# A change to a kernel

A Trainium2 kernel in Tile for eight cores. Each change is traced through the code before it is run; then its result is given, and at the end why.

## The inputs

From the reference program:

~~~python
D_MODEL = 2048
BATCH = 1
SEQ = 256
DEPTH = 1
N_MIXERS = 3
EPS = 1e-6
PLE_DIM = 256
D_FF = -(-8 * D_MODEL // (3 * 256)) * 256
SB_HEAD_DIM = 128
SB_HEADS = D_MODEL // SB_HEAD_DIM
Q_BLOCK = 128
S5_GROUP = 16
S5_GROUPS = D_MODEL // S5_GROUP
S5_STATE = 64
S5_CHUNK = 128
ML_HEADS = 8
ML_QK_DIM = D_MODEL // ML_HEADS // 2
ML_V_DIM = D_MODEL // ML_HEADS
ML_NQK = ML_HEADS * ML_QK_DIM
ML_IN = 2 * ML_NQK + 2 * D_MODEL + 2 * ML_HEADS
ML_CHUNK = 128
N_SB = (DEPTH + 2) // N_MIXERS
N_S5 = (DEPTH + 1) // N_MIXERS
N_ML = DEPTH // N_MIXERS
kernel_name = "hybrid_sb_s5_mlstm_trunk"
_drawn_inputs = setup_float32
def setup_float32(seed: int = 0) -> dict:
    key = jax.random.key(0)
    ks = iter(jax.random.split(key, 40))
    def nrm(shape, scale):
        return jax.random.normal(next(ks), shape, jnp.float32) * scale
    D = D_MODEL
    G, P, GS = S5_GROUPS, S5_STATE, S5_GROUP
    n_idx = jnp.arange(P, dtype=jnp.float32)
    f_bias = jnp.linspace(3.0, 6.0, ML_HEADS, dtype=jnp.float32)
    return {
        "x": nrm((BATCH, SEQ, D), 1.0),
        "p": nrm((DEPTH, BATCH, SEQ, PLE_DIM), 1.0),
        "norm_mix": 1.0 + nrm((DEPTH, D), 0.02),
        "norm_ffn": 1.0 + nrm((DEPTH, D), 0.02),
        "sb_w_in": nrm((N_SB, D, 3 * D), D ** -0.5),
        "sb_q_gain": 1.0 + nrm((N_SB, SB_HEAD_DIM), 0.02),
        "sb_k_gain": 1.0 + nrm((N_SB, SB_HEAD_DIM), 0.02),
        "sb_w_out": nrm((N_SB, D, D), D ** -0.5),
        "s5_w_in": nrm((N_S5, D, D), D ** -0.5),
        "s5_lam_re": -0.5 * jnp.exp(nrm((N_S5, G, P), 0.05)),
        "s5_lam_im": math.pi * n_idx + nrm((N_S5, G, P), 0.05),
        "s5_log_dt": jax.random.uniform(next(ks), (N_S5, G), jnp.float32, math.log(1e-3), math.log(1e-1)),
        "s5_b_re": nrm((N_S5, G, P, GS), (2 * GS) ** -0.5),
        "s5_b_im": nrm((N_S5, G, P, GS), (2 * GS) ** -0.5),
        "s5_c_re": nrm((N_S5, G, GS, P), (2 * P) ** -0.5),
        "s5_c_im": nrm((N_S5, G, GS, P), (2 * P) ** -0.5),
        "s5_d": nrm((N_S5, G, GS), 1.0),
        "s5_w_glu": nrm((N_S5, D, D), D ** -0.5),
        "s5_w_out": nrm((N_S5, D, D), D ** -0.5),
        "ml_w_in": nrm((N_ML, D, ML_IN), D ** -0.5),
        "ml_gate_bias": jnp.concatenate([jnp.zeros((ML_HEADS,), jnp.float32), f_bias])[None, :] + nrm((N_ML, 2 * ML_HEADS), 0.1),
        "ml_head_gain": 1.0 + nrm((N_ML, ML_HEADS, ML_V_DIM), 0.02),
        "ml_w_out": nrm((N_ML, D, D), D ** -0.5),
        "ffn_w_gate": nrm((DEPTH, D, D_FF), D ** -0.5),
        "ffn_w_up": nrm((DEPTH, D, D_FF), D ** -0.5),
        "ffn_w_down": nrm((DEPTH, D_FF, D), D_FF ** -0.5),
        "ple_norm": 1.0 + nrm((DEPTH, D), 0.02),
        "ple_w_gate": nrm((DEPTH, D, D), D ** -0.5),
        "ple_w_proj": nrm((DEPTH, PLE_DIM, D), PLE_DIM ** -0.5),
    }
def setup_float32(seed=0):
    import zlib
    import numpy as np
    out = dict(_drawn_inputs(seed))
    spreads = {}
    factors = {'norm_mix': 4.145, 'norm_ffn': 4.869, 'sb_q_gain': 8.0, 'sb_k_gain': 8.0, 'ple_norm': 8.0}
    for name, (base, spread) in spreads.items():
        noise = np.random.default_rng([zlib.crc32(name.encode()), seed]).standard_normal(out[name].shape)
        drawn = base * np.exp(spread * noise) if base else spread * noise
        out[name] = __import__('jax').numpy.asarray(drawn.astype(out[name].dtype))
    for name, factor in factors.items():
        out[name] = (out[name] * factor).astype(out[name].dtype)
    return out
def setup_inputs():
    return {k: jnp.asarray(v).astype(jnp.bfloat16) for k, v in setup_float32(0).items()}
~~~

## The kernel

This version passes the check below.

~~~python
import concourse.bass as bass
from concourse import mybir
BF = mybir.dt.bfloat16
F32 = mybir.dt.float32
ACT = mybir.ActivationFunctionType
OP = mybir.AluOpType
C8 = ("core_a", "core_b", "hbm")
P = 128
EPS = 1e-6
FF = 704
NEG = -1.0e30
def input_shard_spec():
    return {
        "norm_ffn": (None, C8),
        "ple_norm": (None, C8),
        "sb_w_out": (None, None, C8),
        "ffn_w_gate": (None, None, C8),
        "ffn_w_up": (None, None, C8),
        "ffn_w_down": (None, None, C8),
        "ple_w_gate": (None, None, C8),
        "ple_w_proj": (None, None, C8),
    }
def kernel(tc, ins, outs):
    nc = tc.nc
    with (
        tc.sbuf_pool(name="sb", bufs=1) as sb,
        tc.sbuf_pool(name="wk", bufs=2) as wk,
        tc.psum_pool(name="pt", bufs=1) as pt,
        tc.psum_pool(name="pm", bufs=7) as pm,
    ):
        build(tc, nc, ins, outs[0], sb, wk, pt, pm)
def build(tc, nc, ins, out, sb, wk, pt, pm):
    V, S, G, T, Q = nc.vector, nc.scalar, nc.gpsimd, nc.tensor, nc.sync
    ET = mybir.EngineType
    def bc(ap, n):
        return ap.unsqueeze(2).to_broadcast([ap.shape[0], ap.shape[1], n])
    x = ins["x"][0]
    xt2 = sb.tile([P, 2, 2048], BF, name="xt2", tag="w8")
    xt = [xt2[:, t, :] for t in range(2)]
    gn = sb.tile([16, P], BF, name="gn")
    gn2 = sb.tile([6, P], BF, name="gn2")
    xo = sb.tile([P, 2, 256], BF, name="xo")
    pin = sb.tile([P, 2, 256], BF, name="pin")
    for t in range(2):
        for h in range(2):
            Q.dma_start(out=xt[t][:, h * 1024 : (h + 1) * 1024], in_=x[t * P : (t + 1) * P, h * 1024 : (h + 1) * 1024])
    S.preload_act_table_set("natural_log_exp_and_others")
    S.dma_start(out=gn[:], in_=ins["norm_mix"][0].rearrange("(c p) -> c p", p=P))
    pid = Q.partition_id()
    off = pid * 256
    win = ins["sb_w_in"][0].rearrange("(c p) n -> p c n", p=P)
    wqkv = []
    for i, nm in enumerate(("wq", "wk_", "wv")):
        w = sb.tile([P, 16, 256], BF, name=nm, tag=f"w3_{i}")
        wqkv.append(w)
        for j in range(4):
            Q.dma_start(out=w[:, j * 4 : j * 4 + 4, :], in_=win[:, j * 4 : j * 4 + 4, bass.ds(off + 2048 * i, 256)])
        if i == 0:
            Q.dma_start(out=gn2[0:2, :], in_=ins["norm_ffn"][0].rearrange("(c p) -> c p", p=P))
            Q.dma_start(out=gn2[2:4, :], in_=ins["ple_norm"][0].rearrange("(c p) -> c p", p=P))
            Q.dma_start(out=gn2[4:5, :], in_=ins["sb_q_gain"][:, :])
            Q.dma_start(out=gn2[5:6, :], in_=ins["sb_k_gain"][:, :])
    Q.dma_start(out=xo[:], in_=x.rearrange("(t p) n -> p t n", p=P)[:, :, bass.ds(off, 256)])
    wo = sb.tile([P, 16, 256], BF, name="wo")
    wod = ins["sb_w_out"][0].rearrange("(c p) n -> p c n", p=P)
    for k in range(0, 16, 4):
        Q.dma_start(out=wo[:, k : k + 4], in_=wod[:, k : k + 4])
    gd = ins["ffn_w_gate"][0].rearrange("(c p) n -> p c n", p=P)
    ud = ins["ffn_w_up"][0].rearrange("(c p) n -> p c n", p=P)
    dd = ins["ffn_w_down"][0].rearrange("(r q) n -> q r n", q=FF)
    wgu0 = sb.tile([P, 2, 16, 256], BF, name="wgu0")
    wgu1 = sb.tile([P, 16, 2, 448], BF, name="wgu1")
    wpp = sb.tile([P, 2, 256], BF, name="wpp")
    HJ = [(j * P, min(P, FF - j * P)) for j in range(6)]
    wd = []
    pieces = []
    for i, src in enumerate((gd, ud)):
        for k in range(0, 16, 4):
            pieces.append((wgu0[:, i, k : k + 4], src[:, k : k + 4, 0:256]))
    for i, src in enumerate((gd, ud)):
        for k in range(0, 16, 3):
            e = min(16, k + 3)
            pieces.append((wgu1[:, k:e, i, :], src[:, k:e, 256:704]))
    pieces.append((pin[:], ins["p"][:].flatten_outer_dims().rearrange("(t p) n -> p t n", p=P)))
    pieces.append((wpp[:], ins["ple_w_proj"][0].rearrange("(c p) n -> p c n", p=P)))
    paced = []
    def late_tiles():
        for j, (o, n) in enumerate(HJ):
            if j % 2 == 0:
                w2 = sb.tile([P, 2, 8, 256], BF, name=f"wd{j}", tag=f"w3_{j // 2}")
            w = w2[:, j % 2]
            if j < 5:
                for r in range(0, 8, 4):
                    pieces.append((w[:, r : r + 4], dd[o : o + n, r : r + 4]))
            else:
                d2 = dd[o : o + n].rearrange("q (r b) n -> b q r n", b=2)
                for b in range(2):
                    pieces.append((w[b * 64 : b * 64 + 64, 0:4], d2[b]))
            wd.append(w)
        wpg = sb.tile([P, 16, 256], BF, name="wpg", tag="w8")
        src = ins["ple_w_gate"][0].rearrange("(c p) n -> p c n", p=P)
        for k in range(0, 16, 4):
            pieces.append((wpg[:, k : k + 4], src[:, k : k + 4]))
        return wpg
    def dep(d, on):
        tc.add_manual_dep(d.ins, on.ins.name, mybir.DependencyInfo(mybir.DependencyClass.Sync, mybir.DependencyReason.DATA), reason="pace")
    def load(n, gate=None):
        for i in range(n):
            o, s_ = pieces.pop(0)
            d = Q.dma_start(out=o, in_=s_)
            if gate is not None:
                dep(d, gate)
            elif len(paced) >= 4:
                dep(d, paced[-4])
            paced.append(d)
    ident = sb.tile([P, P], BF, name="ident")
    ones = sb.tile([P, P], BF, name="ones")
    ntri = sb.tile([P, P], BF, name="ntri")
    nones = sb.tile([P, P], BF, name="nones")
    msk = sb.tile([P, 2, P], BF, name="msk")
    on8 = sb.tile([8, P], F32, name="on8")
    zz = sb.tile([P, 512], BF, name="zz")
    mhalf = sb.tile([P, 1], F32, name="mhalf")
    V.memset(zz[:], 0.0)
    V.memset(ones[:], 1.0)
    V.memset(nones[:], -1.0)
    V.memset(msk[:], NEG)
    V.memset(on8[:], 1.0)
    V.memset(mhalf[:], -0.5)
    epst = sb.tile([P, 1], F32, name="epst")
    V.memset(epst[:], EPS)
    G.affine_select(out=ident[:], in_=ones[:], pattern=[[-1, P]], compare_op=OP.is_equal, fill=0.0, base=0, channel_multiplier=1)
    G.affine_select(out=ntri[:], in_=nones[:], pattern=[[-1, P]], compare_op=OP.is_gt, fill=0.0, base=0, channel_multiplier=1)
    G.affine_select(out=msk[:], in_=msk[:], pattern=[[0, 2], [-1, P]], compare_op=OP.is_ge, fill=0.0, base=0, channel_multiplier=1)
    def two(shape, dt, nm):
        return [sb.tile(shape, dt, name=f"{nm}{t}") for t in range(2)]
    mo, eo = two([P, 256], BF, "mo"), two([P, 8, 256], BF, "eo")
    m1, e1 = two([P, 256], BF, "m1"), sb.tile([P, 2, 8, 256], BF, name="e1")
    s1, es1 = two([1, P], F32, "s1"), two([8, P], F32, "es1")
    mh = [sb.tile([n, 2, P], BF, name=f"mh{i}") for i, n in enumerate((P, P, P, P, P, 64))]
    eh = [sb.tile([P, 8 if i < 5 else 9, 2, P], BF, name=f"eh{i}") for i in range(6)]
    m2, e2 = two([P, 256], BF, "m2"), two([P, 8, 256], BF, "e2")
    s2, es2 = two([P, 1], F32, "s2"), two([P, 8, 1], F32, "es2")
    mf, ef = two([P, 256], BF, "mf"), two([P, 8, 256], BF, "ef")
    allb = [b[:] for l in (eo, es1, eh, e2, es2, ef, [e1]) for b in l]
    with (
        tc.collective(replica_groups=[list(range(8))], shared_outs=allb, sems=len(allb) + 3) as cc,
        tc.manual_schedule(engines={ET.PE, ET.Activation, ET.DVE, ET.Pool, ET.SP}),
    ):
        semi = iter(cc.sems)
        def send(dst, src, pat="R p f -> S p R f"):
            s = next(semi)
            n = cc.remote_dma_broadcast_einops(dst, src, remote_sem=s, repeat=pat)
            cc.wait_inc(s, n, acquire=[dst])
        def warm(n, w=512):
            ps = pt.tile([P, 512], F32, name="warm", tag="tp")
            for i in range(n):
                T.matmul(ps[:, 0:w], zz[:, 0:P], zz[:, 0:w], start=True, stop=True)
        def bank(nm):
            return pm.tile([P, 512], F32, name=nm, tag="mm")
        warm(7)
        hT = sb.tile([P, 16, 256], BF, name="hT", tag="hT")
        em = sb.tile([P, 2], F32, name="em")
        r0 = sb.tile([P, 2], F32, name="r0")
        ssx = sb.tile([P, 2], F32, name="ssx")
        dem = sb.tile([P, 2, P], BF, name="dem")
        sqx = sb.tile([P, 2048], BF, name="sqx", tag="sqx")
        gT = sb.tile([P, 22], F32, name="gT")
        gqk = sb.tile([P, 1], F32, name="gqk")
        def gains(src, o, n):
            pg = pt.tile([P, 1024], BF, name="pg", tag="tp")
            T.transpose(pg[:, 0:n], src[:], ident[0:n, 0:n])
            V.tensor_copy(gT[:, o : o + n], pg[:, 0:n])
        def xsq(t):
            S.activation(out=sqx[:], in_=xt[t], func=ACT.Square, accum_out=ssx[:, t : t + 1])
        mx = sb.tile([P, 2], F32, name="mx")
        def xt_mm(t, hf):
            ps = pm.tile([P, 8, P], BF, name="psx", tag="mm")
            for c in range(8):
                k = hf * 8 + c
                T.transpose(ps[:, c, :], xt[t][:, k * P : (k + 1) * P], ident[:])
            return ps
        def xt_out(t, hf, ps, n):
            V.tensor_tensor(out=hT[:, hf * 8 : hf * 8 + n, t * P : (t + 1) * P], in0=ps[:, 0:n], in1=bc(gT[:, hf * 8 : hf * 8 + n], P), op=OP.mult)
            for c in range(n, 8):
                k = hf * 8 + c
                S.mul(out=hT[:, k, t * P : (t + 1) * P], in_=ps[:, c, :], mul=gT[:, k : k + 1])
        def xstat(t):
            V.tensor_scalar(out=mx[:, t : t + 1], in0=ssx[:, t : t + 1], scalar1=1.0 / 2048, scalar2=EPS, op0=OP.mult, op1=OP.add)
            V.tensor_scalar(out=em[:, t : t + 1], in0=mx[:, t : t + 1], scalar1=EPS, scalar2=None, op0=OP.mult)
            V.tensor_scalar(out=dem[:, t, :], in0=ident[:], scalar1=em[:, t : t + 1], scalar2=None, op0=OP.mult)
        def xrow(t):
            S.activation(out=r0[:, t : t + 1], in_=mx[:, t : t + 1], func=ACT.Ln)
            S.activation(out=r0[:, t : t + 1], in_=r0[:, t : t + 1], func=ACT.Exp, scale=-0.5)
        ps = xt_mm(0, 0)
        gains(gn, 0, 16)
        xt_out(0, 0, ps, 5)
        xt_out(0, 1, xt_mm(0, 1), 5)
        xsq(0)
        ps2 = [xt_mm(1, 0), xt_mm(1, 1)]
        for hf in range(2):
            xt_out(1, hf, ps2[hf], 8)
        xstat(0)
        qkT = sb.tile([P, 2, 2, 2, P], F32, name="qkT", tag="sqx")
        qT, kT = qkT[:, 0], qkT[:, 1]
        sqq = sb.tile([P, 2, 2, P], BF, name="sqq")
        sqk = sb.tile([P, 2, 2, P], BF, name="sqk")
        fq = sb.tile([P, 2, 2, P], F32, name="fq")
        fk = sb.tile([P, 2, 2, P], F32, name="fk")
        vn = [sb.tile([P, 256], BF, name=f"vn{t}") for t in range(2)]
        ISQ = float(P) ** -0.5
        pq, pk, pv, pfq, pfk = [[None, None] for i in range(5)]
        def b2(nm):
            return bank(nm)[:, 0:256].rearrange("p (h q) -> p h q", h=2)
        def projT(i, t, k0=0, k1=16):
            p_ = (pq, pk)[i]
            if k0 == 0:
                p_[t] = b2(f"pqk{i}{t}")
            for k in range(k0, k1):
                for h in range(2):
                    T.matmul(p_[t][:, h, :], wqkv[i][:, k, h * P : (h + 1) * P], hT[:, k, t * P : (t + 1) * P], start=(k == 0 and h == 0), stop=(k == 15 and h == 1))
        def sq_(i, t):
            S.activation(out=(sqq, sqk)[i][:, t], in_=(pq, pk)[i][t], func=ACT.Square, scale=ISQ)
        def fmm(i, t):
            pf = (pfq, pfk)[i]
            pf[t] = b2(f"pf{i}{t}")
            T.matmul(pf[t], ones[:], dem[:, t].unsqueeze(1).to_broadcast([P, 2, P]), start=True, stop=False)
            T.matmul(pf[t], ones[:], (sqq, sqk)[i][:, t], start=False, stop=True)
        def fact(i, t):
            f = (fq, fk)[i][:, t]
            S.activation(out=f, in_=(pfq, pfk)[i][t], func=ACT.Ln)
            S.activation(out=f, in_=f, func=ACT.Exp, scale=-0.5)
            if i == 0:
                V.scalar_tensor_tensor(out=qT[:, t], in0=pq[t], scalar=gqk[:, 0:1], in1=f, op0=OP.mult, op1=OP.mult)
            else:
                V.tensor_tensor(out=kT[:, t], in0=pk[t], in1=f, op=OP.mult)
        zu = [None] * 3
        def scores(u):
            zu[u] = bank(f"z{u}")[:, 0:256]
            if u == 0:
                for h in range(2):
                    T.matmul(zu[0][:, h * P : (h + 1) * P], kT[:, 0, h], qT[:, 0, h], start=(h == 0), stop=False)
                T.matmul(zu[0], ident[:], msk[:].rearrange("p h q -> p (h q)"), start=False, stop=True)
            else:
                h = u - 1
                for kb in range(2):
                    T.matmul(zu[u][:, kb * P : (kb + 1) * P], kT[:, kb, h], qT[:, 1, h], start=(kb == 0), stop=False)
                T.matmul(zu[u][:, P:256], ident[:], msk[:, 0, :], start=False, stop=True)
        def projv(t, k0=0, k1=16):
            if k0 == 0:
                pv[t] = bank(f"pv{t}")[:, 0:256]
            for k in range(k0, k1):
                T.matmul(pv[t], hT[:, k, t * P : (t + 1) * P], wqkv[2][:, k, :], start=(k == 0), stop=(k == 15))
        def vnorm(t):
            V.tensor_scalar(out=vn[t][:], in0=pv[t], scalar1=r0[:, t : t + 1], scalar2=None, op0=OP.mult)
        ab = [sb.tile([P, 256], F32, name=f"ab{u}") for u in range(3)]
        sp = [sb.tile([P, 256], BF, name=f"sp{u}") for u in range(3)]
        av = [sb.tile([P, 256], BF, name=f"av{u}") for u in range(3)]
        xT = [sb.tile([P, 2, P], F32, name=f"xT{t}") for t in range(2)]
        xTg = [sb.tile([P, 2, P], F32, name=f"xTg{t}") for t in range(2)]
        ppb = [sb.tile([P, 256], F32, name=f"ppb{t}") for t in range(2)]
        def own_x():
            ps = pt.tile([P, 8, P], BF, name="pxo", tag="tp")
            for t in range(2):
                for c in range(2):
                    T.transpose(ps[:, t * 2 + c, :], xo[:, t, c * P : (c + 1) * P], ident[:])
            for t in range(2):
                S.copy(out=xT[t][:], in_=ps[:, t * 2 : t * 2 + 2, :])
        def xgain(t):
            G.tensor_tensor(out=xTg[t][:], in0=xT[t][:], in1=bc(gT[:, 16:18], P), op=OP.mult)
        def abs_(u):
            S.activation(out=ab[u][:], in_=zu[u], func=ACT.Abs)
        def exp_(u):
            S.activation(out=ab[u][:], in_=ab[u][:], func=ACT.Exp, scale=-1.0)
        def ln_(u):
            S.activation(out=ab[u][:], in_=ab[u][:], func=ACT.Ln, bias=1.0)
        def sp_(u):
            V.scalar_tensor_tensor(out=sp[u][:], in0=zu[u], scalar=0.0, in1=ab[u][:], op0=OP.max, op1=OP.add)
            V.scalar_tensor_tensor(out=ab[u][:], in0=zu[u], scalar=0.0, in1=ab[u][:], op0=OP.min, op1=OP.subtract)
        def cum(u):
            cm = bank(f"cm{u}")[:, 0:256]
            if u == 0:
                T.matmul(cm, ntri[:], sp[0][:], start=True, stop=True)
            else:
                T.matmul(cm, ntri[:], sp[u][:], start=True, stop=False)
                T.matmul(cm[:, 0:P], nones[:], sp[u][:, P:256], start=False, stop=True)
            return cm
        def add_(u, cm):
            V.tensor_tensor(out=ab[u][:], in0=ab[u][:], in1=cm, op=OP.add)
            S.activation(out=av[u][:], in_=ab[u][:], func=ACT.Exp)
        def pout(t, po):
            d = V.tensor_copy(mo[t][:], po[:, 0:256])
            send(eo[t][:], mo[t][:])
            return d
        x1 = [sb.tile([P, 2, P], F32, name=f"x1{t}") for t in range(2)]
        rb = sb.tile([P, 2, P], F32, name="rb")
        pwo = [None, None]
        def wout_mm(t, c, k0=0, k1=16):
            if c == 0 and k0 == 0:
                pwo[t] = b2(f"pwo{t}")
            for k in range(k0, k1):
                T.matmul(pwo[t][:, c, :], wo[:, k, c * P : (c + 1) * P], eo[t][:, k // 2, (k % 2) * P : (k % 2 + 1) * P], start=(k == 0), stop=(k == 15))
        def wout(t):
            ps = pwo[t]
            for c in range(2):
                d = V.scalar_tensor_tensor(out=m1[t][:, c * P : (c + 1) * P], in0=ps[:, c, :], scalar=gT[:, 16 + c : 17 + c], in1=xTg[t][:, c, :], op0=OP.mult, op1=OP.add)
            send(e1[:, t], m1[t][:])
            V.tensor_tensor(out=x1[t][:], in0=ps, in1=xT[t][:], op=OP.add)
            sq = wk.tile([P, 2, P], BF, name="sq1")
            S.activation(out=sq[:], in_=x1[t][:], func=ACT.Square)
            return sq, d
        def x1sum(t, sq):
            pss = bank("pss")
            for c in range(2):
                T.matmul(pss[0:1, 0:P], ones[:, 0:1], sq[:, c, :], start=(c == 0), stop=(c == 1))
            d = V.tensor_copy(s1[t][:], pss[0:1, 0:P])
            send(es1[t][:], s1[t][:], "R p f -> S (R p) f")
            return d
        def rbc(t):
            ps = bank("prb")
            T.matmul(ps[:, 0:P], on8[:], es1[t][:], start=True, stop=True)
            S.activation(out=rb[:, t, :], in_=ps[:, 0:P], func=ACT.Ln, scale=1.0 / 2048, bias=epst[:, 0:1])
            S.activation(out=rb[:, t, :], in_=rb[:, t, :], func=ACT.Exp, scale=-0.5)
        load(1)
        projT(0, 0)
        sq_(0, 0)
        xsq(1)
        projT(1, 0, 0, 8)
        gains(gn2, 16, 6)
        V.scalar_tensor_tensor(out=gqk[:], in0=gT[:, 20:21], scalar=float(P) ** -0.5, in1=gT[:, 21:22], op0=OP.mult, op1=OP.mult)
        fmm(0, 0)
        fact(0, 0)
        projT(1, 0, 8, 16)
        sq_(1, 0)
        xrow(0)
        projT(0, 1, 0, 4)
        fmm(1, 0)
        fact(1, 0)
        xstat(1)
        projT(0, 1, 4, 16)
        sq_(0, 1)
        scores(0)
        abs_(0)
        exp_(0)
        projv(0, 0, 4)
        fmm(0, 1)
        ln_(0)
        fact(0, 1)
        sp_(0)
        projv(0, 4, 16)
        cm0 = cum(0)
        add_(0, cm0)
        vnorm(0)
        projT(1, 1, 0, 10)
        po = bank("po0")
        for h in range(2):
            T.matmul(po[:, h * P : (h + 1) * P], vn[0][:, h * P : (h + 1) * P], av[0][:, h * P : (h + 1) * P], start=True, stop=True)
        g0 = pout(0, po)
        projT(1, 1, 10, 16)
        sq_(1, 1)
        xrow(1)
        projv(1, 0, 3)
        fmm(1, 1)
        fact(1, 1)
        projv(1, 3, 14)
        own_x()
        scores(1)
        scores(2)
        abs_(1)
        exp_(1)
        projv(1, 14, 16)
        abs_(2)
        ln_(1)
        exp_(2)
        sp_(1)
        ln_(2)
        vnorm(1)
        sp_(2)
        xgain(0)
        xgain(1)
        wout_mm(0, 0, 0, 8)
        cm1 = cum(1)
        add_(1, cm1)
        wout_mm(0, 0, 8, 16)
        cm2 = cum(2)
        add_(2, cm2)
        wout_mm(0, 1)
        sqA, d0 = wout(0)
        po = bank("po1")
        for u in (1, 2):
            h = u - 1
            for kb in range(2):
                T.matmul(po[:, h * P : (h + 1) * P], vn[kb][:, h * P : (h + 1) * P], av[u][:, kb * P : (kb + 1) * P], start=(kb == 0), stop=(kb == 1))
        g1 = pout(1, po)
        load(5, g0)
        load(4, g1)
        def e1k(t, k):
            return e1[:, t, k // 2, (k % 2) * P : (k % 2 + 1) * P]
        def gu0(i, t, k0=0, k1=16, ps=None):
            if ps is None:
                ps = b2("gu0")
            for k in range(k0, k1):
                for j in range(2):
                    T.matmul(ps[:, j, :], wgu0[:, i, k, j * P : (j + 1) * P], e1k(t, k), start=(k == 0 and j == 0), stop=(k == 15 and j == 1))
            return ps
        def e1b(k):
            return e1[:, :, k // 2, (k % 2) * P : (k % 2 + 1) * P]
        def act_h(i, g, u, t=None, n=P):
            r = rb[0:n] if t is None else rb[0:n, t].unsqueeze(1).to_broadcast([n, 2, P])
            gs = wk.tile([P, 2, P], F32, name="gs")
            us = wk.tile([P, 2, P], F32, name="us")
            V.tensor_tensor(out=gs[0:n], in0=g, in1=r, op=OP.mult)
            S.activation(out=gs[0:n], in_=gs[0:n], func=ACT.Silu)
            V.tensor_tensor(out=us[0:n], in0=u, in1=r, op=OP.mult)
            V.tensor_tensor(out=mh[i][:], in0=gs[0:n], in1=us[0:n], op=OP.mult)
            if i < 5:
                send(eh[i][:], mh[i][:], "R p a f -> S p R a f")
            else:
                send(eh[5][0:64, 1:9], mh[5][:], "R p a f -> S p R a f")
                send(eh[5][64:128, 0:8], mh[5][:], "R p a f -> S p R a f")
        def pproj1():
            ps = pt.tile([P, 8, P], BF, name="pps", tag="tp")
            for t in range(2):
                for c in range(2):
                    T.transpose(ps[:, t * 2 + c, :], pin[:, t, c * P : (c + 1) * P], ident[:])
            pT = sb.tile([P, 4, P], BF, name="pT")
            S.copy(out=pT[:], in_=ps[:, 0:4, :])
            return pT
        def pproj2(pT):
            pq_ = bank("ppq")
            for t in range(2):
                for c in range(2):
                    T.matmul(pq_[:, t * 256 : t * 256 + 256], pT[:, t * 2 + c, :], wpp[:, c, :], start=(c == 0), stop=(c == 1))
            for t in range(2):
                V.tensor_scalar(out=ppb[t][:], in0=pq_[:, t * 256 : t * 256 + 256], scalar1=0.5, scalar2=None, op0=OP.mult)
        gA = gu0(0, 0)
        for c in range(2):
            wout_mm(1, c)
        sqB, d1 = wout(1)
        wpg = late_tiles()
        x1sum(0, sqA)
        uA = gu0(1, 0, 0, 8)
        d2 = x1sum(1, sqB)
        load(1, d2)
        load(len(pieces))
        uA = gu0(1, 0, 8, 16, uA)
        rbc(0)
        gB = gu0(0, 1)
        rbc(1)
        S.preload_act_table_set("silu_and_others")
        uB = gu0(1, 1)
        act_h(0, gA, uA, 0)
        act_h(1, gB, uB, 1)
        y = {j: bank(f"y{j}").rearrange("p (a t q) -> p a t q", a=2, t=2) for j in range(2, 5)}
        for k in range(16):
            for j in range(2, 5):
                T.matmul(y[j][:, 0], wgu1[:, k, 0, (j - 2) * P : (j - 1) * P], e1b(k), start=(k == 0), stop=False)
        w5 = sb.tile([P, 16, 2, 64], BF, name="w5", tag="hT")
        for j in range(2, 5):
            for k in range(16):
                T.matmul(y[j][:, 1], wgu1[:, k, 1, (j - 2) * P : (j - 1) * P], e1b(k), start=False, stop=(k == 15))
            act_h(j, y[j][:, 0], y[j][:, 1])
            if j < 4:
                S.copy(out=w5[:, :, j - 2, :], in_=wgu1[:, :, j - 2, 384:448])
        pps = pproj1()
        y5 = bank("y5")[:, 0:256].rearrange("p (t q) -> p t q", t=2)
        for k in range(16):
            T.matmul(y5, w5[:, k].rearrange("p a b -> p (a b)"), e1b(k), start=(k == 0), stop=(k == 15))
        u5 = wk.tile([64, 2, P], F32, name="u5")
        S.copy(out=u5[:], in_=y5[64:128])
        act_h(5, y5[0:64], u5[:], None, 64)
        x2 = [sb.tile([P, 2, P], F32, name=f"x2{t}") for t in range(2)]
        x2t = [sb.tile([P, 256], F32, name=f"x2t{t}") for t in range(2)]
        hr = [sb.tile([P, 1], F32, name=f"hr{t}") for t in range(2)]
        pd = [None, None]
        def hk(j, t, r):
            if j < 2:
                return eh[t][:, r, j, :]
            return eh[j][:, r, t, :]
        def down_mm(t, js):
            if pd[t] is None:
                pd[t] = pm.tile([P, 2, P], F32, name=f"pdn{t}", tag="mm")
            for j in js:
                for r in range(8 if j < 5 else 4):
                    for c in range(2):
                        h = hk(j, t, r) if j < 5 else eh[5][:, 2 * r + 1, t, :]
                        T.matmul(pd[t][:, c, :], wd[j][:, r, c * P : (c + 1) * P], h, start=(j == 0 and r == 0 and c == 0), stop=(j == 5 and r == 3 and c == 1))
        def down_out(t):
            V.tensor_tensor(out=x2[t][:], in0=pd[t][:], in1=x1[t][:], op=OP.add)
            V.tensor_tensor(out=m2[t][:].rearrange("p (c q) -> p c q", c=2), in0=x2[t][:], in1=bc(gT[:, 18:20], P), op=OP.mult)
            send(e2[t][:], m2[t][:])
            sq = wk.tile([P, 2, P], BF, name="sq2")
            S.activation(out=sq[:], in_=x2[t][:], func=ACT.Square)
            x2b = wk.tile([P, 2, P], BF, name="x2b")
            V.tensor_copy(x2b[:], x2[t][:])
            return sq, x2b
        def x2sum(t, sq, x2b):
            pss = bank("pss2")
            for c in range(2):
                T.matmul(pss[:, 0:1], sq[:, c, :], ones[:, 0:1], start=(c == 0), stop=(c == 1))
            V.tensor_copy(s2[t][:], pss[:, 0:1])
            send(es2[t][:], s2[t][:])
            px = pt.tile([P, 8, P], BF, name="px2", tag="tp")
            for c in range(2):
                T.transpose(px[:, c, :], x2b[:, c, :], ident[:])
            V.tensor_tensor(out=x2t[t][:].rearrange("p (c d) -> p c d", c=2), in0=px[:, 0:2, :], in1=ppb[t][:].rearrange("p (c d) -> p c d", c=2), op=OP.add)
        def hrow(t):
            ss = wk.tile([P, 1], F32, name="ss2")
            V.tensor_reduce(out=ss[:], in_=es2[t][:].rearrange("p r o -> p (r o)"), axis=mybir.AxisListType.X, op=OP.add)
            V.tensor_scalar(out=ss[:], in0=ss[:], scalar1=4.0 / 2048, scalar2=4.0 * EPS, op0=OP.mult, op1=OP.add)
            G.tensor_tensor(out=hr[t][:], in0=ss[:], in1=mhalf[:], op=OP.pow)
        def ple_mm(t, k0, k1, ps=None):
            if ps is None:
                ps = bank("ppl")
            for k in range(k0, k1):
                T.matmul(ps[:, 0:256], e2[t][:, k // 2, (k % 2) * P : (k % 2 + 1) * P], wpg[:, k, :], start=(k == 0), stop=(k == 15))
            return ps
        def ple_out(t, ps):
            th = wk.tile([P, 256], F32, name="th")
            S.activation(out=th[:], in_=ps[:, 0:256], func=ACT.Tanh, scale=hr[t][:, 0:1])
            V.tensor_tensor(out=th[:], in0=th[:], in1=ppb[t][:], op=OP.mult)
            V.tensor_tensor(out=mf[t][:], in0=th[:], in1=x2t[t][:], op=OP.add)
            od = out[0, t * P : (t + 1) * P, :].rearrange("p (r f) -> p r f", r=8)
            if t == 0:
                send(ef[t][:], mf[t][:])
                return [(od, ef[t][:], Q)]
            r = []
            for b in range(2):
                sl = slice(b * 64, b * 64 + 64)
                send(ef[t][sl], mf[t][sl])
                r.append((od[sl], ef[t][sl], (Q, S)[b]))
            return r
        down_mm(0, range(2))
        pproj2(pps)
        down_mm(1, range(2))
        down_mm(0, range(2, 6))
        a = down_out(0)
        down_mm(1, range(2, 4))
        x2sum(0, *a)
        hrow(0)
        down_mm(1, range(4, 6))
        b = down_out(1)
        ps0 = ple_mm(0, 0, 8)
        x2sum(1, *b)
        ps0 = ple_mm(0, 8, 16, ps0)
        o0 = ple_out(0, ps0)
        hrow(1)
        ps1 = ple_mm(1, 0, 16)
        o1 = ple_out(1, ps1)
        for i, (o, e, q) in enumerate(o0 + o1):
            d = q.dma_start(out=o, in_=e)
~~~

## The check

Each version is built for the chip and then run in the instruction-level simulator with its race detector on. The run must end, and the outputs must be finite and agree with the reference within bounds. A version can fail by a data race, a semaphore race, a deadlock, NaN or inf, wrong values, a read of memory that it has not written, or a refusal by the build. The simulator fills memory that was never written with NaN and refuses most reads of bytes that still belong to an earlier tile. Tile gives a tile its slot at its first write; tiles of one tag take their slots in the order in which the code first writes them, while other ready work may be reordered; a deadlock over slots is found when the kernel is built.

## Change 1, to the kernel above

~~~diff
--- before.py
+++ after.py
@@ -41,9 +41,10 @@
     gn2 = sb.tile([6, P], BF, name="gn2")
     xo = sb.tile([P, 2, 256], BF, name="xo")
     pin = sb.tile([P, 2, 256], BF, name="pin")
-    for t in range(2):
+    def xload(t):
         for h in range(2):
             Q.dma_start(out=xt[t][:, h * 1024 : (h + 1) * 1024], in_=x[t * P : (t + 1) * P, h * 1024 : (h + 1) * 1024])
+    xload(0)
     S.preload_act_table_set("natural_log_exp_and_others")
     S.dma_start(out=gn[:], in_=ins["norm_mix"][0].rearrange("(c p) -> c p", p=P))
     pid = Q.partition_id()
@@ -55,6 +56,8 @@
         wqkv.append(w)
         for j in range(4):
             Q.dma_start(out=w[:, j * 4 : j * 4 + 4, :], in_=win[:, j * 4 : j * 4 + 4, bass.ds(off + 2048 * i, 256)])
+        if i == 1:
+            xload(1)
         if i == 0:
             Q.dma_start(out=gn2[0:2, :], in_=ins["norm_ffn"][0].rearrange("(c p) -> c p", p=P))
             Q.dma_start(out=gn2[2:4, :], in_=ins["ple_norm"][0].rearrange("(c p) -> c p", p=P))
@@ -164,7 +167,7 @@
         r0 = sb.tile([P, 2], F32, name="r0")
         ssx = sb.tile([P, 2], F32, name="ssx")
         dem = sb.tile([P, 2, P], BF, name="dem")
-        sqx = sb.tile([P, 2048], BF, name="sqx", tag="sqx")
+        sqx = wgu1[:].rearrange("p a b c -> p (a b c)")[:, 0:2048]
         gT = sb.tile([P, 22], F32, name="gT")
         gqk = sb.tile([P, 1], F32, name="gqk")
         def gains(src, o, n):
@@ -172,7 +175,7 @@
             T.transpose(pg[:, 0:n], src[:], ident[0:n, 0:n])
             V.tensor_copy(gT[:, o : o + n], pg[:, 0:n])
         def xsq(t):
-            S.activation(out=sqx[:], in_=xt[t], func=ACT.Square, accum_out=ssx[:, t : t + 1])
+            S.activation(out=sqx, in_=xt[t], func=ACT.Square, accum_out=ssx[:, t : t + 1])
         mx = sb.tile([P, 2], F32, name="mx")
         def xt_mm(t, hf):
             ps = pm.tile([P, 8, P], BF, name="psx", tag="mm")
@@ -197,11 +200,8 @@
         xt_out(0, 0, ps, 5)
         xt_out(0, 1, xt_mm(0, 1), 5)
         xsq(0)
-        ps2 = [xt_mm(1, 0), xt_mm(1, 1)]
-        for hf in range(2):
-            xt_out(1, hf, ps2[hf], 8)
         xstat(0)
-        qkT = sb.tile([P, 2, 2, 2, P], F32, name="qkT", tag="sqx")
+        qkT = sb.tile([P, 2, 2, 2, P], F32, name="qkT")
         qT, kT = qkT[:, 0], qkT[:, 1]
         sqq = sb.tile([P, 2, 2, P], BF, name="sqq")
         sqk = sb.tile([P, 2, 2, P], BF, name="sqk")
@@ -257,7 +257,7 @@
         sp = [sb.tile([P, 256], BF, name=f"sp{u}") for u in range(3)]
         av = [sb.tile([P, 256], BF, name=f"av{u}") for u in range(3)]
         xT = [sb.tile([P, 2, P], F32, name=f"xT{t}") for t in range(2)]
-        xTg = [sb.tile([P, 2, P], F32, name=f"xTg{t}") for t in range(2)]
+        xTg = [sb.tile([P, 2, P], F32, name=f"xTg{t}", tag=f"xTg{t}") for t in range(2)]
         ppb = [sb.tile([P, 256], F32, name=f"ppb{t}") for t in range(2)]
         def own_x():
             ps = pt.tile([P, 8, P], BF, name="pxo", tag="tp")
@@ -321,71 +321,75 @@
             T.matmul(ps[:, 0:P], on8[:], es1[t][:], start=True, stop=True)
             S.activation(out=rb[:, t, :], in_=ps[:, 0:P], func=ACT.Ln, scale=1.0 / 2048, bias=epst[:, 0:1])
             S.activation(out=rb[:, t, :], in_=rb[:, t, :], func=ACT.Exp, scale=-0.5)
-        load(1)
         projT(0, 0)
         sq_(0, 0)
-        xsq(1)
-        projT(1, 0, 0, 8)
+        xrow(0)
+        projT(1, 0, 0, 6)
         gains(gn2, 16, 6)
         V.scalar_tensor_tensor(out=gqk[:], in0=gT[:, 20:21], scalar=float(P) ** -0.5, in1=gT[:, 21:22], op0=OP.mult, op1=OP.mult)
         fmm(0, 0)
         fact(0, 0)
-        projT(1, 0, 8, 16)
+        projT(1, 0, 6, 16)
         sq_(1, 0)
-        xrow(0)
-        projT(0, 1, 0, 4)
+        warm(1)
         fmm(1, 0)
         fact(1, 0)
-        xstat(1)
-        projT(0, 1, 4, 16)
-        sq_(0, 1)
+        ps2 = [xt_mm(1, 0), xt_mm(1, 1)]
+        for hf in range(2):
+            xt_out(1, hf, ps2[hf], 8)
+        projv(0, 0, 4)
         scores(0)
         abs_(0)
         exp_(0)
-        projv(0, 0, 4)
-        fmm(0, 1)
         ln_(0)
-        fact(0, 1)
         sp_(0)
-        projv(0, 4, 16)
+        projv(0, 4, 14)
         cm0 = cum(0)
+        projv(0, 14, 16)
         add_(0, cm0)
         vnorm(0)
-        projT(1, 1, 0, 10)
+        xsq(1)
+        xstat(1)
+        projT(0, 1, 0, 4)
         po = bank("po0")
         for h in range(2):
             T.matmul(po[:, h * P : (h + 1) * P], vn[0][:, h * P : (h + 1) * P], av[0][:, h * P : (h + 1) * P], start=True, stop=True)
         g0 = pout(0, po)
-        projT(1, 1, 10, 16)
+        projT(0, 1, 4, 16)
+        sq_(0, 1)
+        xrow(1)
+        projT(1, 1, 0, 4)
+        fmm(0, 1)
+        fact(0, 1)
+        projT(1, 1, 4, 16)
         sq_(1, 1)
-        xrow(1)
-        projv(1, 0, 3)
+        own_x()
+        xgain(0)
+        xgain(1)
+        wout_mm(0, 0, 0, 6)
         fmm(1, 1)
         fact(1, 1)
-        projv(1, 3, 14)
-        own_x()
+        wout_mm(0, 0, 6, 16)
+        wout_mm(0, 1)
+        sqA, d0 = wout(0)
         scores(1)
         scores(2)
         abs_(1)
         exp_(1)
-        projv(1, 14, 16)
         abs_(2)
         ln_(1)
+        sp_(1)
         exp_(2)
-        sp_(1)
         ln_(2)
+        projv(1, 0, 8)
+        cm1 = cum(1)
+        sp_(2)
+        add_(1, cm1)
+        projv(1, 8, 16)
+        cm2 = cum(2)
         vnorm(1)
-        sp_(2)
-        xgain(0)
-        xgain(1)
-        wout_mm(0, 0, 0, 8)
-        cm1 = cum(1)
-        add_(1, cm1)
-        wout_mm(0, 0, 8, 16)
-        cm2 = cum(2)
         add_(2, cm2)
-        wout_mm(0, 1)
-        sqA, d0 = wout(0)
+        x1sum(0, sqA)
         po = bank("po1")
         for u in (1, 2):
             h = u - 1
@@ -393,6 +397,7 @@
                 T.matmul(po[:, h * P : (h + 1) * P], vn[kb][:, h * P : (h + 1) * P], av[u][:, kb * P : (kb + 1) * P], start=(kb == 0), stop=(kb == 1))
         g1 = pout(1, po)
         load(5, g0)
+        load(4, d0)
         load(4, g1)
         def e1k(t, k):
             return e1[:, t, k // 2, (k % 2) * P : (k % 2 + 1) * P]
@@ -434,27 +439,28 @@
             for t in range(2):
                 V.tensor_scalar(out=ppb[t][:], in0=pq_[:, t * 256 : t * 256 + 256], scalar1=0.5, scalar2=None, op0=OP.mult)
         gA = gu0(0, 0)
+        uA = gu0(1, 0)
+        y = {j: bank(f"y{j}").rearrange("p (a t q) -> p a t q", a=2, t=2) for j in range(2, 5)}
+        def gate1(t):
+            for k in range(16):
+                for j in range(2, 5):
+                    T.matmul(y[j][:, 0, t], wgu1[:, k, 0, (j - 2) * P : (j - 1) * P], e1k(t, k), start=(k == 0 and t == 0), stop=False)
         for c in range(2):
             wout_mm(1, c)
         sqB, d1 = wout(1)
         wpg = late_tiles()
-        x1sum(0, sqA)
-        uA = gu0(1, 0, 0, 8)
+        gate1(0)
         d2 = x1sum(1, sqB)
         load(1, d2)
         load(len(pieces))
-        uA = gu0(1, 0, 8, 16, uA)
+        gB = gu0(0, 1)
         rbc(0)
-        gB = gu0(0, 1)
         rbc(1)
         S.preload_act_table_set("silu_and_others")
+        act_h(0, gA, uA, 0)
         uB = gu0(1, 1)
-        act_h(0, gA, uA, 0)
         act_h(1, gB, uB, 1)
-        y = {j: bank(f"y{j}").rearrange("p (a t q) -> p a t q", a=2, t=2) for j in range(2, 5)}
-        for k in range(16):
-            for j in range(2, 5):
-                T.matmul(y[j][:, 0], wgu1[:, k, 0, (j - 2) * P : (j - 1) * P], e1b(k), start=(k == 0), stop=False)
+        gate1(1)
         w5 = sb.tile([P, 16, 2, 64], BF, name="w5", tag="hT")
         for j in range(2, 5):
             for k in range(16):
@@ -470,6 +476,9 @@
         S.copy(out=u5[:], in_=y5[64:128])
         act_h(5, y5[0:64], u5[:], None, 64)
         x2 = [sb.tile([P, 2, P], F32, name=f"x2{t}") for t in range(2)]
+        x1g = [sb.tile([P, 2, P], F32, name=f"x1g{t}", tag=f"xTg{t}") for t in range(2)]
+        for t in range(2):
+            G.tensor_tensor(out=x1g[t][:], in0=x1[t][:], in1=bc(gT[:, 18:20], P), op=OP.mult)
         x2t = [sb.tile([P, 256], F32, name=f"x2t{t}") for t in range(2)]
         hr = [sb.tile([P, 1], F32, name=f"hr{t}") for t in range(2)]
         pd = [None, None]
@@ -486,9 +495,10 @@
                         h = hk(j, t, r) if j < 5 else eh[5][:, 2 * r + 1, t, :]
                         T.matmul(pd[t][:, c, :], wd[j][:, r, c * P : (c + 1) * P], h, start=(j == 0 and r == 0 and c == 0), stop=(j == 5 and r == 3 and c == 1))
         def down_out(t):
+            for c in range(2):
+                V.scalar_tensor_tensor(out=m2[t][:, c * P : (c + 1) * P], in0=pd[t][:, c, :], scalar=gT[:, 18 + c : 19 + c], in1=x1g[t][:, c, :], op0=OP.mult, op1=OP.add)
+            send(e2[t][:], m2[t][:])
             V.tensor_tensor(out=x2[t][:], in0=pd[t][:], in1=x1[t][:], op=OP.add)
-            V.tensor_tensor(out=m2[t][:].rearrange("p (c q) -> p c q", c=2), in0=x2[t][:], in1=bc(gT[:, 18:20], P), op=OP.mult)
-            send(e2[t][:], m2[t][:])
             sq = wk.tile([P, 2, P], BF, name="sq2")
             S.activation(out=sq[:], in_=x2[t][:], func=ACT.Square)
             x2b = wk.tile([P, 2, P], BF, name="x2b")
@@ -519,17 +529,17 @@
             th = wk.tile([P, 256], F32, name="th")
             S.activation(out=th[:], in_=ps[:, 0:256], func=ACT.Tanh, scale=hr[t][:, 0:1])
             V.tensor_tensor(out=th[:], in0=th[:], in1=ppb[t][:], op=OP.mult)
-            V.tensor_tensor(out=mf[t][:], in0=th[:], in1=x2t[t][:], op=OP.add)
+            last = V.tensor_tensor(out=mf[t][:], in0=th[:], in1=x2t[t][:], op=OP.add)
             od = out[0, t * P : (t + 1) * P, :].rearrange("p (r f) -> p r f", r=8)
             if t == 0:
                 send(ef[t][:], mf[t][:])
-                return [(od, ef[t][:], Q)]
+                return [(od, ef[t][:], Q)], last
             r = []
             for b in range(2):
                 sl = slice(b * 64, b * 64 + 64)
                 send(ef[t][sl], mf[t][sl])
                 r.append((od[sl], ef[t][sl], (Q, S)[b]))
-            return r
+            return r, last
         down_mm(0, range(2))
         pproj2(pps)
         down_mm(1, range(2))
@@ -543,9 +553,11 @@
         ps0 = ple_mm(0, 0, 8)
         x2sum(1, *b)
         ps0 = ple_mm(0, 8, 16, ps0)
-        o0 = ple_out(0, ps0)
+        o0, _ = ple_out(0, ps0)
         hrow(1)
         ps1 = ple_mm(1, 0, 16)
-        o1 = ple_out(1, ps1)
+        o1, last = ple_out(1, ps1)
         for i, (o, e, q) in enumerate(o0 + o1):
             d = q.dma_start(out=o, in_=e)
+            if i == 0:
+                dep(d, last)
~~~

### Trace

1. The diff, hunk by hunk.
 - `xload(t)`: the x half-loads on `Q` split. `xload(0)` stays first, and `xload(1)` goes after the `i == 1` weight loads. It touches `xt2`, tag `w8`.
 - `sqx` becomes a view of the first 2048 elements of `wgu1`, and `xsq` writes that view.
 - The transposes of `xt[1]` leave the prologue. `qkT` drops tag `sqx` and takes its own.
 - `xTg{t}` gets an explicit tag.
 - The prologue and attention order is rewritten: the first `load(1)` goes, `warm(1)` is added, and `projv(0)`, `scores(0)`, `xsq(1)`, `xstat(1)`, `wout_mm(0, ...)` and `x1sum(0, sqA)` move.
 - `load(4, d0)` is added between `load(5, g0)` and `load(4, g1)`.
 - `uA` is computed whole and early. `y` is split into `gate1(0)` and `gate1(1)`, with `gate1(0)` before `load(1, d2)`. `act_h(0)` goes before `uB`.
 - `x1g[t]` is added on tag `xTg{t}`, computed on GpSimd.
 - `down_out` computes `m2` straight from `pd` and `x1g`.
 - `ple_out` also returns `last`, and the first output DMA waits on it.

2. `xload(1)`. Its readers are `xt_mm(1, ...)` and `xsq(1)`. Both are traced after the load, under the same slice `xt[1]`. The other user of `w8` is `wpg`, whose DMAs are popped only in `load(len(pieces))`, after `xsq(1)`. This closes.

3. `sqx` inside `wgu1`. A row of `wgu1` for one k is 2 * 448 = 896 elements. The view [0, 2048) covers k = 0, k = 1 and the first 256 elements of k = 2. Can it overwrite loaded weights? `xsq(0)` and `xsq(1)` are both traced before any `load` call, since `load(1)` is gone, so the DMAs into k = 0..2 are later writes of the same tile and wait for ACT. No line reads `sqx`. This closes. The scratch write does not touch k = 3..15.

4. `qkT` is 8 * 128 fp32 = 4 KiB per partition, and the removed `sqx` slot was also 4 KiB. `x1g` shares the slots of `xTg`. There is no SBUF growth.

5. Prologue producers.
 - `xrow(0)` reads `mx[:, 0]`, written by `xstat(0)`.
 - `fmm(0,0)` reads `dem[:, 0]`, also from `xstat(0)`.
 - `gqk` is written before `fact(0, 0)`.
 - `xstat(1)` and its `dem[:, 1]` precede `fmm(0, 1)`; `xrow(1)` follows `xstat(1)` and precedes `vnorm(1)`.
 - `projv(0)` and `scores(0)` use only t = 0.
 - `projT(0, 1)` comes after `xt_out(1, ...)`.
 - `xgain` reads `gT[:, 16:18]`, filled by `gains(gn2, 16, 6)`.
 
 All have writers first.

6. The seven `mm` banks. At the attention peak z1, z2, pv1, cm1, cm2 and pss make six, and po1 follows. Later gA, uA, pwo1, y2, y3 and y4 make six. pwo1 is read by `wout(1)` on DVE, which needs `eo[1]` and no later PE work. After it, gA, uA, y2, y3, y4, gB and the first prb make seven. The second prb waits for the first one's `Ln`, which ACT runs without a later matmul. uB then takes the slot of gA or of the second prb, whichever frees first. No cycle is found.

7. Accumulation in `y[j]`. `start=(k == 0 and t == 0)` clears the bits of the bank once per j. Columns for t = 1 and for `y[j][:, 1]` are first written with `start=False` onto clear bits, so they overwrite, as the Trainium skill's PSUM page states for a matmul without `first_mm`. No other group opens in those banks meanwhile. The flags are right.

8. Does `gate1(0)` find its weights loaded? It reads `wgu1[:, k, 0, (j - 2) * P : (j - 1) * P]` for k = 0..15. The list `pieces` begins with 4 + 4 = 8 pieces of `wgu0` (indices 0 to 7). The gate half of `wgu1` follows from `for k in range(0, 16, 3)`, which gives k = 0, 3, 6, 9, 12, 15, six pieces:
 - index 8: k 0..2
 - index 9: k 3..5
 - index 10: k 6..8
 - index 11: k 9..11
 - index 12: k 12..14
 - index 13: k 15 only

 The loads traced before `gate1(0)` are `load(5, g0)` with indices 0 to 4, `load(4, d0)` with 5 to 8, and `load(4, g1)` with 9 to 12. That is 13 pieces.

9. Run by hand. `gate1(0)` at k = 0 uses index 8, present. k = 7 uses index 10, present. k = 14 uses index 12, present. k = 15 uses index 13, which is popped only by `load(1, d2)`, written after `d2 = x1sum(1, sqB)`, itself written after `gate1(0)`. Before the change the y loop stood after `load(len(pieces))`, so every piece had been issued by then.

10. Could anything else write `wgu1[:, 15, 0, 0:384]` first? That range starts at element 15 * 896 = 13440, far past the 2048 scratch elements, and index 12 ends at k = 14. No writer precedes it. Could the scheduler move the DMA ahead? Tile tracks dependencies in trace order, so the read has no producer to wait for and the later DMA becomes a write-after-read. The DMA also waits on `d2`, whose PE matmuls follow `gate1(0)` in the manual PE order. So the read comes first on every schedule, and it is ordered, which makes it no race.

11. Remaining places.
 - `gu0(0,0)` and `gu0(1,0)` need indices 0 to 7, all issued.
 - `x1g` is first written after the `wout` readers of `xTg`. Its inputs `x1` and `gT` are in SBUF, so GpSimd may take them.
 - In `down_out`, one tensor input is PSUM (`pd`) and the other SBUF, which is legal. The algebra (pd + x1) * g equals pd * g + x1 * g.
 - The count of `send` calls is unchanged.
 - `dep(d, last)` holds only an output DMA, traced after every send, so nothing that produces `last` waits behind it.

12. Weighing. The one certain fault is that `gate1(0)` at k = 15 takes stationary weights from bytes of `wgu1` that nothing has written, 13 pieces issued against 14 needed. Those bytes hold the simulator's NaN fill, so a NaN in `y` would be the consequence; the read of unwritten memory comes first. The forecast is a failure by that read, with NaN as the alternative label.

Verdict before the run: it reads memory that it has not written, or goes out of bounds (chance of passing: 3 in 100).

### Result

The version read memory that it had not written, or went out of bounds.

~~~text
concourse.bass_interp.WorkerFailure: Worker process crashed during simulation: 1 (exit code 1), 2 (exit code 1), 3 (exit code 1), 4 (exit code 1), 5 (exit code 1), 6 (exit code 1), 7 (exit code 1), 8 (exit code 1)
Worker 1 raised RuntimeError: Attempt to read data for sbuf tensor wgu1_145 (id: 16) accessed memory that's uninitialized
(The other workers' errors are in this exception's `raised`, and on stderr.)
~~~

## Trying a fix

Steps 8 to 10 found this: the uninitialized read of `wgu1_145` is `gate1(0)` at k = 15, whose index 13 comes only with `load(1, d2)`. Fourteen pieces must be issued before it; raising `load(4, g1)` to five supplies the last and keeps the gate half early.

~~~diff
--- before.py
+++ after.py
@@ -399,5 +399,5 @@
         load(5, g0)
         load(4, d0)
-        load(4, g1)
+        load(5, g1)
         def e1k(t, k):
             return e1[:, t, k // 2, (k % 2) * P : (k % 2 + 1) * P]
~~~

Pieces 0 to 13 are then all traced before `gate1(0)`, so k = 15 waits for its DMA. That piece's pace dependency is on `g1`, which needs none of these weights, so no cycle arises from it. `load(1, d2)` takes index 14, still before the up half's readers. No tile or bank is added. The remaining risk is a second fault hidden behind the early stop, in the new bank order, in `x1g` or in the output wait. Chance of passing: 88 in 100.

The patched version passed the check.

The run confirms that 14 pieces before `gate1(0)` suffice and that no second fault which the check can see stood behind the early stop; it was in the simulator, the patched version was not run on a chip. The patch cures the fault and keeps `gate1(0)` early. It gives up the `d2` gate on index 13, which now waits for `g1`. The k = 15 part of `gate1(0)` could instead stand after `load(1, d2)`.

## Why change 1 failed

Tile follows dependencies in traced order: a DMA traced after a read is no producer of it. A chip would multiply with whatever bytes lay in the k = 15 slice, so its result could be wrong too; not run.

The trace in hindsight. The forecast was right, and steps 8 and 9 decided it. Step 10 rightly ruled out the scratch and an earlier DMA. The result names the tensor but not k. The patched version's pass supports, for the simulator only, what steps 6, 7 and 11 say of the seven `mm` banks, the `y` accumulation flags and the shared `xTg` slots.

To carry over. When matmuls are moved ahead of a paced weight load, count the pieces popped before them and check that every slice the matmuls read is among them, down to the last, which here is a short piece holding k = 15 alone.
